# A change to a kernel

A Trainium2 kernel in raw Bass. Each change is traced through the code before it is run; then its result is given, and at the end why.

## The inputs

From the reference program:

~~~python
D_MODEL = 1024
BATCH = 1
SEQ = 256
DEPTH = 2
MLSTM_HEADS = 4
MLSTM_QK_DIM = 128
MLSTM_V_DIM = 256
MLSTM_CHUNK = 64
CONV_K = 4
SB_HEADS = 16
SB_HEAD_DIM = D_MODEL // SB_HEADS
Q_BLOCK = 128
N_EXPERTS = 64
TOP_K = 8
N_GROUPS = 8
TOPK_GROUPS = 4
EXPERT_FF = 128
SHARED_FF = 256
ROUTED_SCALE = 2.5
EPS = 1e-6
MLSTM_QK = MLSTM_HEADS * MLSTM_QK_DIM
MLSTM_V = MLSTM_HEADS * MLSTM_V_DIM
SB_WIDTH = SB_HEADS * SB_HEAD_DIM
IN_WIDTH = 2 * MLSTM_QK + 2 * MLSTM_V + 2 * MLSTM_HEADS + 3 * SB_WIDTH + 2 * D_MODEL
kernel_name = 'hybrid_mlstm_stickbreak_moe'
_drawn_inputs = setup_inputs
def setup_inputs(seed: int = 0) -> dict:
    key = jax.random.key(seed)
    ks = jax.random.split(key, 24)
    nrm = lambda k, shape, sc: jax.random.normal(k, shape, jnp.float32) * sc
    E, F, FS = N_EXPERTS, EXPERT_FF, SHARED_FF
    return {
        'x': nrm(ks[0], (BATCH, SEQ, D_MODEL), 1.0),
        'c': nrm(ks[1], (BATCH, D_MODEL), 1.0),
        'ada_w': nrm(ks[2], (DEPTH, D_MODEL, 6 * D_MODEL), 0.5 * D_MODEL ** -0.5),
        'ada_b': nrm(ks[3], (DEPTH, 6 * D_MODEL), 0.02),
        'norm1_w': 1.0 + nrm(ks[4], (DEPTH, D_MODEL), 0.05),
        'w_in': nrm(ks[5], (DEPTH, D_MODEL, IN_WIDTH), D_MODEL ** -0.5),
        'conv_w': nrm(ks[6], (DEPTH, CONV_K, 2 * MLSTM_QK), CONV_K ** -0.5),
        'conv_b': nrm(ks[7], (DEPTH, 2 * MLSTM_QK), 0.02),
        'm_igate_b': nrm(ks[8], (DEPTH, MLSTM_HEADS), 0.1),
        'm_fgate_b': 3.0 + nrm(ks[9], (DEPTH, MLSTM_HEADS), 0.5),
        'm_norm_w': 1.0 + nrm(ks[10], (DEPTH, MLSTM_V), 0.05),
        'w_proj_a': nrm(ks[11], (DEPTH, MLSTM_V, D_MODEL), MLSTM_V ** -0.5),
        'w_proj_b': nrm(ks[12], (DEPTH, SB_WIDTH, D_MODEL), SB_WIDTH ** -0.5),
        'w_out': nrm(ks[13], (DEPTH, D_MODEL, D_MODEL), D_MODEL ** -0.5),
        'norm2_w': 1.0 + nrm(ks[14], (DEPTH, D_MODEL), 0.05),
        'router_w': nrm(ks[15], (DEPTH, D_MODEL, E), D_MODEL ** -0.5),
        'router_b': nrm(ks[16], (DEPTH, E), 0.01),
        'w_gate': nrm(ks[17], (DEPTH, E, D_MODEL, F), D_MODEL ** -0.5),
        'w_up': nrm(ks[18], (DEPTH, E, D_MODEL, F), D_MODEL ** -0.5),
        'w_down': nrm(ks[19], (DEPTH, E, F, D_MODEL), F ** -0.5),
        'sh_gate': nrm(ks[20], (DEPTH, D_MODEL, FS), D_MODEL ** -0.5),
        'sh_up': nrm(ks[21], (DEPTH, D_MODEL, FS), D_MODEL ** -0.5),
        'sh_down': nrm(ks[22], (DEPTH, FS, D_MODEL), FS ** -0.5),
        'final_norm_w': 1.0 + nrm(ks[23], (D_MODEL,), 0.05),
    }
def setup_inputs(seed=0):
    import zlib
    import numpy as np
    out = dict(_drawn_inputs(seed))
    spreads = {}
    factors = {'conv_b': 4.56, 'm_igate_b': 64.0}
    for name, (base, spread) in spreads.items():
        noise = np.random.default_rng([zlib.crc32(name.encode()), seed]).standard_normal(out[name].shape)
        drawn = base * np.exp(spread * noise) if base else spread * noise
        out[name] = __import__('jax').numpy.asarray(drawn.astype(out[name].dtype))
    for name, factor in factors.items():
        out[name] = (out[name] * factor).astype(out[name].dtype)
    return out
~~~

## The kernel

This version passes the check below. Parts that the changes do not touch are left out, as marked.

~~~python
from contextlib import ExitStack
import concourse.bass as bass
from concourse import mybir
F32 = mybir.dt.float32
F32R = mybir.dt.float32r
ALU = mybir.AluOpType
ACT = mybir.ActivationFunctionType
AX = mybir.AxisListType
P = 128
EPS = 1e-6
ROUTED_SCALE = 2.5
TOP_K, TOPK_GROUPS, N_GROUPS = 8, 4, 8
RING = 4
AHEAD = RING - 1
MASKED = -1e30
# ... lines 16 to 23 stand in the diff
def hold(eng, sem):
    eng.sem_inc(sem, 1)
class Steps:
    def __init__(self, eng, sem, per_layer):
        self.eng, self.sem, self.per_layer = eng, sem, per_layer
# ... lines 29 to 38 stand in the diff
    _, T, D = x.shape
    L = ada_w.shape[0]
    TB, KB = T // P, D // P
    E, FF = w_gate.shape[1], w_gate.shape[3]
    H = m_igate_b.shape[1]
    QK = conv_w.shape[2] // (2 * H)
    V = w_proj_a.shape[1] // H
    DH = 64
    NPAIR = D // (2 * DH)
    NT = conv_w.shape[1]
    assert TB == 2 and KB == 8 and QK == P and V == 2 * P and FF == P and E % 4 == 0 and NPAIR == 8
    sizes = [H * QK, H * QK, H * V, H * V, H, H, D, D, D, D, D]
    MQ, MK, MV, MO, MI, MF, SQ, SK, SV, GA, GB = [sum(sizes[:i]) for i in range(11)]
# ... lines 52 to 57 stand in the diff
    g_sb = 0
    g_ml = g_sb + NPAIR // PAIRS_IT * SB_U // RING
# ... lines 60 to 65 left out
    with ExitStack() as ctx:
        def sb(name, shape, dt=F32):
            return ctx.enter_context(nc.sbuf_tensor(name, shape, dt))
        def sem(name):
            return ctx.enter_context(nc.semaphore(name))
        PS = ctx.enter_context(nc.psum_tensor("PS", [P, 8, 512], F32))
# ... lines 72 to 74 left out
        ada_raw = sb("ada_raw", [P, 2, 2 * D])
        ada_acc = sb("ada_acc", [P, 2 * D])
# ... lines 77 to 83 left out
        ga_sb = sb("ga_sb", [P, KB, T])
# ... lines 85 to 97 left out
        qk_hi = sb("qk_hi", [P, 2, T], F32R)
        qk_lo = sb("qk_lo", [P, 2, T], F32R)
# ... lines 100 to 104 left out
        qk_pad = sb("qk_pad", [P, 2, NT - 1 + T])
        conv = sb("conv", [P, 2, T])
# ... lines 107 to 119 left out
        cond = sb("cond", [P, KB])
# ... lines 121 to 153 left out
        lo_ready = sem("lo_ready")
        unit_used = sem("unit_used")
# ... lines 156 to 163 stand in the diff
        adan_used = sem("adan_used")
        g2_loaded = sem("g2_loaded")
# ... lines 166 to 174 left out
        acc_ready = sem("acc_ready")
        ada_red = sem("ada_red")
# ... lines 177 to 183 left out
        qkhi_ready = sem("qkhi_ready")
        qk_ready = sem("qk_ready")
# ... lines 186 to 199 left out
        g_evac = sem("g_evac")
        pad_ready = sem("pad_ready")
        conv_ready = sem("conv_ready")
# ... lines 203 to 237 left out
        pool_held, pe_held, dve_held = sem("pool_held"), sem("pe_held"), sem("dve_held")
        EV = E + 2
        ND = STEPS
# ... lines 241 to 244 left out
        def _(sp_e):
            sp_e.dma_start(x_sb[:], x.rearrange("o (t p) d -> p (o t) d", p=P)).then_inc(x_loaded, 16)
            def load(src, g, i, width=1024):
                sp_e.wait_ge(lo_ready, g * RING + i + 1)
                sp_e.dma_start(raw[:, i % RING, 0:width].rearrange("p (k n) -> p k n", n=src.shape[-1]),
                               src).then_inc(raw_loaded[i % RING], 16)
            def cols(w, l, col, n=P, k0=0, nk=KB):
                v = w[ds(l), :, ds(col, n)].rearrange("o (p k) n -> (o p) k n", k=KB)
                return v[:, k0:k0 + nk, :]
# ... lines 254 to 261 left out
            with sp_e.Fori(0, L) as l:
                g = l * GL
                load(cols(w_in, l, MI, 2 * H), g, 0, 2 * H * KB)
                with sp_e.Fori(0, NPAIR // PAIRS_IT) as it:
# ... lines 266 to 275 stand in the diff
                    load(cols(w_in, l, it * QK + MK), gi, 2)
                    load(cols(w_in, l, it * V + MV, V, 0, 4), gi, 3)
                    load(cols(w_in, l, it * V + MV, V, 4, 4), gi, 4)
# ... lines 279 to 313 left out
                load(shared_out(l, 1), g + g_post, 3)
            sp_e.wait_ge(out_ready, 1)
            sp_e.dma_start(out.rearrange("o (t p) d -> p (o t) d", p=P), x_sb[:]).then_inc(stored, 16)
# ... lines 317 to 322 stand in the diff
                ks[0] += 1
                ins.then_inc(consts, 1)
# ... lines 325 to 327 left out
            step(nc.gpsimd.affine_select(out=ident[:], in_=ident[:], compare_op=ALU.not_equal, fill=1.0,
                                         base=0, pattern=[[-1, P]], channel_multiplier=1))
# ... lines 330 to 333 left out
            step(nc.gpsimd.affine_select(out=f, in_=f, compare_op=ALU.is_gt, fill=MASKED,
                                         base=0, pattern=[[1, P]], channel_multiplier=-1))
# ... lines 336 to 338 left out
            step(nc.gpsimd.affine_select(out=f, in_=f, compare_op=ALU.is_ge, fill=0.0,
                                         base=0, pattern=[[-1, P]], channel_multiplier=1))
            step(nc.gpsimd.tensor_copy(negtri[:], f))
            step(nc.gpsimd.memset(head_sel[:], 0.0))
            step(nc.gpsimd.affine_select(out=head_sel[:], in_=head_sel[:], compare_op=ALU.not_equal, fill=1.0,
                                         base=0, pattern=[[-1, H], [0, P]], channel_multiplier=1))
# ... lines 345 to 358 stand in the diff
                load_small(par_rows[0:NT * KB, :], conv_w[ds(l)].rearrange("o t (b p) -> (o t b) p", p=P))
                load_small(par_rows[NT * KB:NT * KB + KB, :], conv_b[ds(l), :].rearrange("o (b p) -> (o b) p", p=P))
                load_small(par_rows[NT * KB + KB:NROW, :], m_norm_w[ds(l), :].rearrange("o (b p) -> (o b) p", p=P))
# ... lines 362 to 368 left out
                load_small(g1_sb[:], ada_b[ds(l), 2 * D:3 * D].to_broadcast([P, D]))
                load_small(rb[:], router_b[ds(l), :].to_broadcast([P, E]))
                assert len(small) == N_SMALL
# ... lines 372 to 396 stand in the diff
                    for s in range(2):
                        pool.wait_ge(hid_full, l * EV + it * EXP_IT + (2 * s + 2))
                        hold(pool, pool_held)
                        src = gates_dram[ds(it * EXP_IT + 2 * s, 2), :].rearrange("(o e) t -> o (e t)", o=1).to_broadcast([P, 2 * T])
                        pool.dma_start(gate_b[:, 2 * s:2 * s + 2, :].rearrange("p e t -> p (e t)"), src
                                       ).then_inc(gate_loaded[s], 16)
                    with pool.If_lt(pool.to_reg(l), L - 1):
                        pool.wait_ge(adan_used, l * 16 + it + 1)
                        hold(pool, pool_held)
                        nl = nc.s_assert_within(l + 1, 0, L - 1,
                                                skip_runtime_bounds_check_because="l < L - 1 in this branch")
# ... lines 408 to 413 stand in the diff
        @block.scalar
        def _(act):
            act.wait_ge(c_loaded, 16)
            nc.scalar.activation(c_sb[:, 1, :], c_sb[:, 0, :], ACT.Sigmoid).then_inc(sig_ready, 1)
            def split(g, i, width=1024):
                act.wait_ge(unit_used, g * RING + i + 1)
                act.wait_ge(raw_loaded[i % RING], (g + i // RING + 1) * 16)
                nc.scalar.activation(w_hi[:, i % RING, 0:width], raw[:, i % RING, 0:width], ACT.Copy
                                     ).then_inc(hi_ready, 1)
            def used(g, i):
                act.wait_ge(unit_used, g * RING + (i + 1 + RING))
# ... lines 425 to 430 left out
            def norm_hi(n):
                for b in range(4):
                    act.wait_ge(hf_ready, n * 4 + (b + 1))
                    nc.scalar.activation(h_hi[:, 2 * b:2 * b + 2, :], h_full[:, b % 2, :].rearrange(
                        "p (k t) -> p k t", t=T), ACT.Copy).then_inc(hhi_ready, 1)
            act.wait_ge(mix_added, 4)
            with act.Fori(0, L) as l:
# ... lines 438 to 451 left out
                with act.Fori(0, NPAIR // PAIRS_IT) as it:
                    gi = g + g_sb + it * (SB_U // RING)
                    pr = l * NPAIR + it * PAIRS_IT
                    def att_part(n):
# ... lines 456 to 459 left out
                        nc.scalar.activation(att_hi[:], att[:], ACT.Copy).then_inc(atthi_ready, 1)
                    def av_part(n, jj):
                        act.wait_ge(av_done, n + 1)
                        for a in range(2):
# ... lines 464 to 483 stand in the diff
                        nc.scalar.activation(zt[:], PS[:, 4 + 2 * (j % 2):6 + 2 * (j % 2), 0:CAUSAL], ACT.Abs
                                             ).then_inc(ln_ready, 1)
                        act.wait_ge(ln_ready, n * 3 + 1)
# ... lines 487 to 500 stand in the diff
                                     ).then_inc(mb_ready, 1)
# ... lines 502 to 510 left out
                with act.Fori(0, H) as it:
# ... lines 512 to 515 left out
                    used(gi, 2)
# ... lines 517 to 523 stand in the diff
                    nc.scalar.activation(v_hi[:, :, 0:V], PS[:, 1, :].rearrange("p (a v) -> p a v", v=V), ACT.Copy
# ... lines 525 to 538 stand in the diff
                                             accum_out=st[:, 3, t:t + 1]).then_inc(sq_ready, 1)
                    split(gi, 8 + AHEAD)
                    used(gi, 8)
                    nc.scalar.activation(gb_sb[:, ds(it * 2, 2), :], PS[:, 7, :].rearrange("p (a t) -> p a t", t=T),
                                         ACT.Copy).then_inc(g_evac, 1)
                    act.wait_ge(hmf_ready, n + 1)
                    nc.scalar.activation(hm_hi[:, ds(it * 2, 2), :], conv[:], ACT.Copy).then_inc(hmhi_ready, 1)
                with act.Fori(0, KB // 2) as it:
                    gi = g + g_pj + it * (PJ_U // RING)
                    for b in range(2):
# ... lines 549 to 557 left out
                        nc.scalar.activation(h_hi[:, ds(it * 2 + b), :], y1.rearrange("p (a t) -> p a t", a=1),
                                             ACT.Copy).then_inc(yhi_ready, 1)
# ... lines 560 to 568 left out
                def hidden(n, par, gi, i):
# ... lines 570 to 572 left out
                    nc.scalar.activation(hid_hi[:, par, :], conv[:, par, :], ACT.Copy).then_inc(hidhi_ready, 1)
# ... lines 574 to 584 left out
            act.wait_ge(mix_added, L * 8 + 4)
            norm_in(L * 2)
        @block.vector
        def _(dve):
            steps = Steps(dve, dve_step, ND)
# ... lines 590 to 596 stand in the diff
            dve.sem_inc(y_ready, 1)
            dve.sem_inc(hid_full, 3)
            dve.wait_ge(x_loaded, 16)
            dve.sem_inc(mix_added, 4)
            dve.wait_ge(sig_ready, 1)
            v.tensor_tensor(cond[:], c_sb[:, 0, :], c_sb[:, 1, :], ALU.mult).then_inc(row_v, 1)
            dve.wait_ge(row_v, 1)
            v.memset(ada_acc[:], 0.0).then_inc(row_v, 1)
            dve.wait_ge(row_v, 2)
            for k in range(KB):
                dve.wait_ge(ada0_loaded[k % 3], (k // 3 + 1) * 16)
# ... lines 608 to 614 stand in the diff
                v.tensor_tensor(w_lo[:, s, 0:width], raw[:, s, 0:width], w_hi[:, s, 0:width].bitcast(F32),
                                ALU.subtract).then_inc(lo_ready, 1)
            def used(g, i):
                dve.wait_ge(unit_used, g * RING + (i + 1 + RING))
# ... lines 619 to 634 left out
            def modulated(n, which):
# ... lines 636 to 645 left out
                def low(b):
                    dve.wait_ge(hhi_ready, n * 4 + b + 1)
                    v.tensor_tensor(h_lo[:, 2 * b:2 * b + 2, :], h_full[:, b % 2, :].rearrange("p (k t) -> p k t", t=T),
                                    h_hi[:, 2 * b:2 * b + 2, :].bitcast(F32), ALU.subtract).then_inc(h_ready, 1)
                full(0)
                for b in range(1, 4):
# ... lines 652 to 661 stand in the diff
                                            ALU.add, ALU.mult))
# ... lines 663 to 670 stand in the diff
                norm(l * 2)
                dve.wait_ge(par_t, l * 1 + 1)
                link(v.tensor_copy(par[:], PS[:, 6, 0:NROW]))
                dve.wait_ge(ada_red, l * 3 + 1)
# ... lines 675 to 689 left out
                v.tensor_tensor(r_e, r_b, r_f, ALU.add).then_inc(row_v, 1)
                dve.wait_ge(row_a, l * 3 + 3)
# ... lines 692 to 699 stand in the diff
                    pr = l * NPAIR + it * PAIRS_IT
                    def att_part(n):
                        dve.wait_ge(atthi_ready, n + 1)
                        v.tensor_tensor(att_lo[:], att[:], att_hi[:].bitcast(F32), ALU.subtract).then_inc(attlo_ready, 1)
                    def av_part(n, jj):
                        dve.wait_ge(hshi_ready, n * 2 + 2)
                        for a in range(2):
                            q = slice(a * DH, (a + 1) * DH)
                            ins = v.tensor_tensor(hs_lo[q, ds(jj), :], PS[q, 3:4, a * T:(a + 1) * T],
# ... lines 709 to 717 stand in the diff
                        v.tensor_tensor(qk_lo[:, 1, :], PS[:, 0, T:2 * T], qk_hi[:, 1, :].bitcast(F32),
# ... lines 719 to 732 stand in the diff
                        dve.wait_ge(sp_ready, n + 1)
# ... lines 734 to 747 stand in the diff
                              ).then_inc(cols_ready, 1)
                dve.wait_ge(ada_red, l * 3 + 2)
                v.tensor_tensor(ab[:, 1, 1, :], PS[:, 1, 64:64 + KB], bcol[:, 2, :], ALU.add).then_inc(cols_ready, 1)
# ... lines 751 to 758 stand in the diff
                    n = l * H + it
                    steps.at(l * ND + n_mid + it * N_HEAD)
                    split(gi, 1 + AHEAD)
# ... lines 762 to 789 stand in the diff
                    v.tensor_tensor(S_f[:, 0:T], PS[:, 3, 0:T], w_s0[:, ds(it), :].rearrange("p a t -> p (a t)"),
                                    ALU.mult)
                    v.tensor_tensor(S_f[:, T:CAUSAL], PS[:, 3, T:CAUSAL],
                                    w_s1[:, ds(it), :].rearrange("p a t -> p (a t)"), ALU.mult).then_inc(sf_ready, 1)
                    dve.wait_ge(shi_ready, n + 1)
                    v.tensor_tensor(S_lo, S_f, S_hi.bitcast(F32), ALU.subtract).then_inc(s_ready, 1)
# ... lines 796 to 807 left out
                    link(v.tensor_tensor(st[:, 6, :], st[:, 5, :], st[:, 2, :], ALU.mult))
                    for t in range(TB):
# ... lines 810 to 818 stand in the diff
                        ins = v.scalar_tensor_tensor(conv[:, b, :], PS[:, 6, b * T:(b + 1) * T],
                                                     par[:, ds(it * 2 + (NT * KB + KB + b))], mo_sb[:, b, :],
                                                     ALU.mult, ALU.mult)
                    ins.then_inc(hmf_ready, 1)
                    dve.wait_ge(hmhi_ready, n + 1)
                    v.tensor_tensor(hm_lo[:, ds(it * 2, 2), :], conv[:], hm_hi[:, ds(it * 2, 2), :].bitcast(F32),
                                    ALU.subtract).then_inc(hm_ready, 1)
# ... lines 826 to 833 stand in the diff
                v.tensor_tensor(g2_sb[:], PS[:, 0:2, :].rearrange("p a b -> p (a b)"), g2_sb[:], ALU.add
                                ).then_inc(g_ready, 1)
                n_ada = n_ml + steps.k
                with dve.Fori(0, KB // 2) as it:
                    gi = g + g_pj + it * (PJ_U // RING)
                    steps.at(l * ND + n_ada + it * 4)
                    for b in range(2):
# ... lines 841 to 848 left out
                        v.tensor_tensor(y1, y1, y2, ALU.add).then_inc(yf_ready, 1)
                        dve.wait_ge(yhi_ready, n + 1)
                        v.tensor_tensor(h_lo[:, ds(it * 2 + b), :], y1.rearrange("p (a t) -> p a t", a=1),
                                        h_hi[:, ds(it * 2 + b), :].bitcast(F32), ALU.subtract).then_inc(y_ready, 1)
                n_pj = n_ada + KB // 2 * 4
                steps.at(l * ND + n_pj)
                for i in range(8):
                    split(g + g_out, i + 1 + AHEAD, E * KB if i + 1 + AHEAD == 9 else 1024)
                    if i % 4 == 3:
                        used(g + g_out, i + 1)
                        h = i // 4
                        for t in range(TB):
                            bank = (6 if h == 0 else 0) + t
# ... lines 862 to 915 left out
                def hidden(n, par, gate):
# ... lines 917 to 923 left out
                    v.tensor_tensor(hid_lo[:, par, :], conv[:, par, :], hid_hi[:, par, :].bitcast(F32),
                                    ALU.subtract).then_inc(hid_ready, 1)
                split(g + g_out, 11 + AHEAD)
# ... lines 927 to 937 stand in the diff
                        split(gi, 3 * e + AHEAD)
                        split(gi, 3 * e + 1 + AHEAD)
                        if e % 2 == 0:
# ... lines 941 to 951 stand in the diff
                hidden(l * EV + (E + 1), 0, None)
                used(g + g_post, 3)
# ... lines 954 to 965 left out
            dve.wait_ge(par_loaded, (L * N_SMALL + 1) * 16)
# ... lines 967 to 971 left out
        def _(pe):
            mm = nc.tensor.matmul
            pe.sem_inc(unit_used, RING)
# ... lines 975 to 983 left out
            def feat_major(g, i, out, rhs=None):
                w = unit(g, i, P)
                rh, rl = rhs or (h_hi, h_lo)
                for k in range(KB):
                    ins = three(out, (w[0][:, k, :], w[1][:, k, :]), (rh[:, k, :], rl[:, k, :]), k == 0, k == KB - 1)
                ins.then_inc(unit_used, 1)
            def token_major(g, i, q):
                w = unit(g, i, V, 4)
                for t in range(TB):
                    for k in range(4):
                        kk = 4 * q + k
                        ins = three(PS[:, 1, t * V:(t + 1) * V],
                                    (h_hi[:, kk, t * P:(t + 1) * P], h_lo[:, kk, t * P:(t + 1) * P]),
                                    (w[0][:, k, :], w[1][:, k, :]), kk == 0 and t == 0, kk == KB - 1)
                ins.then_inc(unit_used, 1)
            def turn(n):
                for t in range(TB):
                    pe.wait_ge(xn_ready, n * 2 + (t + 1))
                    for k in range(KB):
                        col = (k % 2) * T + t * P
# ... lines 1004 to 1016 left out
            with pe.Fori(0, L) as l:
# ... lines 1018 to 1034 left out
                with pe.Fori(0, NPAIR // PAIRS_IT) as it:
                    gi = g + g_sb + it * (SB_U // RING)
                    pr = l * NPAIR + it * PAIRS_IT
                    def scores(n, j):
                        pe.wait_ge(qk_ready, l * (NPAIR + H) + (it * PAIRS_IT + j) + 1)
                        for a in range(2):
                            q = slice(a * DH, (a + 1) * DH)
                            bank = 4 + 2 * (j % 2) + a
# ... lines 1043 to 1049 left out
                    def sums(n, j):
                        pe.wait_ge(splo_ready, n + 1)
                        for a in range(2):
                            bank = 4 + 2 * (j % 2) + a
# ... lines 1054 to 1060 left out
                    def values(n, j):
                        pe.wait_ge(v_ready, l * NVAL + it * (PAIRS_IT // 2) + (j // 2 + 1))
                        pe.wait_ge(attlo_ready, n + 1)
                        f = slice(j % 2 * P, (j % 2 + 1) * P)
                        for a in range(2):
                            o = PS[:, 3, a * T:(a + 1) * T]
                            three(o, (sv_hi[:, 0, f], sv_lo[:, 0, f]),
                                  (att_hi[:, a, 0:T], att_lo[:, a, 0:T]), True, False)
                            ins = three(o[:, P:T], (sv_hi[:, 1, f], sv_lo[:, 1, f]),
# ... lines 1070 to 1087 stand in the diff
                    for t in range(TB):
                        nc.tensor.transpose(PS[:, 1, (r * TB + t) * H:(r * TB + t + 1) * H],
# ... lines 1090 to 1094 left out
                pe.wait_ge(acc_ready, l * 3 + 2)
                pe.wait_ge(cols_ready, l * 2 + 1)
                ones_cols(D, 64, 1)
                ones_rows(0, 4).then_inc(ada_red, 1)
                with pe.Fori(0, H) as it:
# ... lines 1100 to 1107 left out
                    pe.wait_ge(qk_ready, l * (NPAIR + H) + it + (NPAIR + 1))
# ... lines 1109 to 1114 left out
                    pe.wait_ge(v_ready, l * NVAL + it + (NPAIR // 2 + 1))
                    pe.wait_ge(s_ready, n + 2)
                    pe.wait_ge(g_ready, l * 2 + 1)
                    for t in range(TB):
                        for s in range(t + 1):
                            col = t * P if s == 0 else T
# ... lines 1121 to 1214 left out
~~~

## The check

Each version is built for the chip and then run in the instruction-level simulator with its race detector on. The run must end, and the outputs must be finite and agree with the reference within bounds. A version can fail by a data race, a semaphore race, a deadlock, NaN or inf, wrong values, a read of memory that it has not written, or a refusal by the build. The simulator fills memory that was never written with NaN and refuses most reads of bytes that still belong to an earlier tile.

## Change 1, to the kernel above

~~~diff
--- before.py
+++ after.py
@@ -16,8 +16,8 @@
 FAR = 3e38
 N_SMALL = 11
 N_CONST = 17
-N_HEAD = 23
-STEPS = 234
+N_HEAD = 22
+STEPS = 227
 LEXP = "natural_log_exp_and_others"
 def ds(i, n=1):
     return bass.ds(i, n)
@@ -29,10 +29,14 @@
         self.base, self.k = 0, 0
     def at(self, base):
         self.base, self.k = base, 0
-    def link(self, ins):
+    def count(self, ins):
         self.k += 1
         ins.then_inc(self.sem, 1)
-        self.eng.wait_ge(self.sem, self.base + self.k)
+    def wait_for(self, k):
+        self.eng.wait_ge(self.sem, self.base + k)
+    def link(self, ins):
+        self.count(ins)
+        self.wait_for(self.k)
 def trunk(nc, x, c, ada_w, ada_b, norm1_w, w_in, conv_w, conv_b, m_igate_b, m_fgate_b, m_norm_w,
           w_proj_a, w_proj_b, w_out, norm2_w, router_w, router_b, w_gate, w_up, w_down,
           sh_gate, sh_up, sh_down, final_norm_w, gates_dram, out):
@@ -52,6 +56,7 @@
     EG = E // N_GROUPS
     CAUSAL = T + P
     PAIRS_IT, SB_U = 4, 16
+    SBQ = [1, 4, 8, 12]
     ML_U = 8
     PJ_U = 4
     EXP_IT = 4
@@ -156,8 +161,9 @@
         x_loaded = sem("x_loaded")
         c_loaded = sem("c_loaded")
         par_loaded = sem("par_loaded")
-        ada_loaded = [sem("ada_loaded0"), sem("ada_loaded1")]
-        ada_used = sem("ada_used")
+        ada_loaded = sem("ada_loaded")
+        ada_summed = sem("ada_summed")
+        ada_zero = sem("ada_zero")
         ada0_loaded = [sem(f"ada0_loaded{i}") for i in range(3)]
         ada0_used = sem("ada0_used")
         adan_loaded = sem("adan_loaded")
@@ -266,10 +272,12 @@
                     gi = g + g_sb + it * (SB_U // RING)
                     col = it * (PAIRS_IT * P)
                     for j in range(PAIRS_IT):
-                        load(cols(w_in, l, col + (SQ + j * P)), gi, 4 * j + 1)
-                        load(cols(w_in, l, col + (SK + j * P)), gi, 4 * j + 2)
-                        load(cols(w_in, l, col + (SV + j // 2 * 2 * P), 2 * P, j % 2 * 4, 4), gi, 4 * j + 3)
-                        load(cols(w_in, l, col + (GA + j * P)), gi, 4 * j + 4)
+                        load(cols(w_in, l, col + (SQ + j * P)), gi, SBQ[j])
+                        load(cols(w_in, l, col + (SK + j * P)), gi, SBQ[j] + 1)
+                        load(cols(w_in, l, col + (SV + j // 2 * 2 * P), 2 * P, j % 2 * 4, 4), gi, SBQ[j] + 2)
+                        if j:
+                            load(cols(w_in, l, col + (GA + (j - 1) * P)), gi, SBQ[j] + 3)
+                    load(cols(w_in, l, col + (GA + (PAIRS_IT - 1) * P)), gi, SB_U)
                 with sp_e.Fori(0, H) as it:
                     gi = g + g_ml + it * (ML_U // RING)
                     load(cols(w_in, l, it * QK + MQ), gi, 1)
@@ -317,6 +325,7 @@
             sp_e.wait_ge(stored, 16)
         @block.gpsimd
         def _(pool):
+            pool.sem_inc(ada_summed, 2)
             pool.dma_start(c_sb[:, 0, :], c.rearrange("o (p k) -> (o p) k", k=KB)).then_inc(c_loaded, 16)
             ks = [0]
             def step(ins):
@@ -345,14 +354,33 @@
             step(nc.gpsimd.memset(v_lo[:].bitcast(F32), 0.0))
             step(nc.gpsimd.tensor_copy(v_hi[:, :, V:VA], ones[:, 0:4].rearrange("p (a b) -> p a b", b=2)))
             step(nc.gpsimd.memset(qk_pad[:], 0.0))
-            def load_ada(l, part, k, i, slot):
-                pool.wait_ge(ada_used, i + 1)
+            def ada_add(dst, src, k):
+                return nc.gpsimd.scalar_tensor_tensor(dst, src, cond[:, ds(k)], dst, ALU.mult, ALU.add)
+            def conditioning(l, part):
+                pool.wait_ge(ada_red, l * 3 + part)
                 hold(pool, pool_held)
-                pool.dma_start(ada_raw[:, slot, :],
-                               ada_w[ds(l), :, part * 2 * D:(part + 1) * 2 * D].rearrange(
-                                   "o (p k) n -> (o p) k n", k=KB)[:, ds(k), :]).then_inc(ada_loaded[slot], 16)
+                nc.gpsimd.memset(ada_acc[:], 0.0).then_inc(ada_zero, 1)
+                pool.wait_ge(ada_zero, l * 3 + part)
+                hold(pool, pool_held)
+                with pool.Fori(0, KB // 2) as it:
+                    n = l * KB + (part - 1) * (KB // 2) + it
+                    pool.wait_ge(ada_summed, n * 2 + 2)
+                    hold(pool, pool_held)
+                    for j in range(2):
+                        pool.dma_start(ada_raw[:, j, :],
+                                       ada_w[ds(l), :, part * 2 * D:(part + 1) * 2 * D].rearrange(
+                                           "o (p k) n -> (o p) k n", k=KB)[:, ds(it * 2 + j), :]).then_inc(ada_loaded, 16)
+                    pool.wait_ge(ada_loaded, n * 32 + 32)
+                    hold(pool, pool_held)
+                    for j in range(2):
+                        ada_add(ada_acc[:], ada_raw[:, j, :], it * 2 + j).then_inc(ada_summed, 1)
+                        pool.wait_ge(ada_summed, n * 2 + (j + 3))
+                        hold(pool, pool_held)
+                pool.sem_inc(acc_ready, 1)
             assert ks[0] == N_CONST, ks[0]
             with pool.Fori(0, L) as l:
+                pool.wait_ge(adan_used, l * 16 + 1)
+                pool.sem_inc(acc_ready, 1)
                 small = []
                 def load_small(dst, src):
                     small.append(pool.dma_start(dst, src).then_inc(par_loaded, 16))
@@ -372,25 +400,22 @@
                 pool.wait_ge(mix_added, l * 8 + 4)
                 hold(pool, pool_held)
                 pool.dma_start(g2_sb[:], ada_b[ds(l), 5 * D:6 * D].to_broadcast([P, D])).then_inc(g2_loaded, 16)
-                pool.wait_ge(adan_used, l * 16 + 1)
-                hold(pool, pool_held)
-                with pool.Fori(0, NPAIR // PAIRS_IT) as it:
-                    for j in range(PAIRS_IT):
-                        load_ada(l, 1, it * PAIRS_IT + j, l * (2 * KB) + it * PAIRS_IT + j, j % 2)
+                conditioning(l, 1)
                 pool.wait_ge(w_ready, l * (2 * H) + 2 * H)
                 hold(pool, pool_held)
                 for w in (w_s0[:, :, 0:P], w_s1):
                     nc.gpsimd.affine_select(out=w, in_=w, compare_op=ALU.is_ge, fill=0.0, base=0,
                                             pattern=[[0, H], [1, P]], channel_multiplier=-1).then_inc(w_masked, 1)
-                with pool.Fori(0, H) as it:
-                    for j in range(2):
-                        load_ada(l, 2, it * 2 + j, l * (2 * KB) + KB + it * 2 + j, j)
+                conditioning(l, 2)
                 pool.wait_ge(gT_ready, l * 1 + 1)
                 hold(pool, pool_held)
                 pool.dma_start(gates_dram, gT).then_inc(gT_stored, 16)
                 pool.wait_ge(gT_stored, l * 16 + 16)
                 hold(pool, pool_held)
-                pool.wait_ge(ada_used, l * (2 * KB) + (2 * KB + 2))
+                pool.wait_ge(ada_red, l * 3 + 3)
+                hold(pool, pool_held)
+                nc.gpsimd.memset(ada_acc[:], 0.0).then_inc(ada_zero, 1)
+                pool.wait_ge(ada_zero, l * 3 + 3)
                 hold(pool, pool_held)
                 with pool.Fori(0, 2) as half, pool.Fori(0, KB) as k:
                     it = half * KB + k
@@ -408,6 +433,9 @@
                         pool.dma_start(ada_raw[:, 0, 0:D],
                                        ada_w[ds(nl), :, ds(half * D, D)].rearrange(
                                            "o (p k) n -> (o p) k n", k=KB)[:, ds(k), :]).then_inc(adan_loaded, 16)
+                        pool.wait_ge(adan_loaded, (l * 16 + it + 1) * 16)
+                        hold(pool, pool_held)
+                        ada_add(ada_acc[:, ds(half * D, D)], ada_raw[:, 0, 0:D], k).then_inc(adan_used, 1)
             pool.wait_ge(mix_added, L * 8 + 4)
             pool.dma_start(g1_sb[:], final_norm_w.rearrange("(o d) -> o d", o=1).to_broadcast([P, D])
                            ).then_inc(par_loaded, 16)
@@ -464,20 +492,24 @@
                             q = slice(a * DH, (a + 1) * DH)
                             nc.scalar.activation(hs_hi[q, ds(jj), :],
                                                  PS[q, 3:4, a * T:(a + 1) * T], ACT.Copy).then_inc(hshi_ready, 1)
+                    def ga_part(i, jj, bank=2):
+                        split(gi, i + AHEAD)
+                        used(gi, i)
+                        nc.scalar.activation(ga_sb[:, ds(jj), :], PS[:, bank:bank + 1, 0:T], ACT.Copy).then_inc(g_evac, 1)
                     for j in range(PAIRS_IT):
-                        n = pr + j
-                        split(gi, 4 * j + 1 + AHEAD)
-                        split(gi, 4 * j + 2 + AHEAD)
-                        used(gi, 4 * j + 2)
+                        n, u = pr + j, SBQ[j]
+                        split(gi, u + AHEAD)
+                        split(gi, u + 1 + AHEAD)
+                        used(gi, u + 1)
                         nc.scalar.activation(qk_hi[:, 0, :], PS[:, 0, 0:T], ACT.Copy, scale=DH ** -0.5
                                              ).then_inc(qkhi_ready, 1)
                         nc.scalar.activation(qk_hi[:, 1, :], PS[:, 0, T:2 * T], ACT.Copy).then_inc(qkhi_ready, 1)
                         if j:
                             par2 = (j - 1) % 2
                             att_part(n - 1)
-                        split(gi, 4 * j + 3 + AHEAD)
+                        split(gi, u + 2 + AHEAD)
                         if j % 2:
-                            used(gi, 4 * j + 3)
+                            used(gi, u + 2)
                             nc.scalar.activation(sv_hi[:].rearrange("p a b -> p (a b)"), PS[:, 1, :], ACT.Copy
                                                  ).then_inc(vhi_ready, 1)
                         act.wait_ge(z_done, n + 1)
@@ -487,14 +519,12 @@
                         nc.scalar.activation(zt[:], zt[:], ACT.Exp, scale=-1.0).then_inc(ln_ready, 1)
                         act.wait_ge(ln_ready, n * 3 + 2)
                         nc.scalar.activation(zt[:], zt[:], ACT.Ln, bias=1.0).then_inc(ln_ready, 1)
-                        split(gi, 4 * j + 4 + AHEAD)
-                        used(gi, 4 * j + 4)
-                        nc.scalar.activation(ga_sb[:, ds(it * PAIRS_IT + j), :], PS[:, 2:3, 0:T], ACT.Copy
-                                             ).then_inc(g_evac, 1)
                         if j:
+                            ga_part(u + 3, it * PAIRS_IT + (j - 1))
                             av_part(n - 1, it * PAIRS_IT + (j - 1))
                     par2 = (PAIRS_IT - 1) % 2
                     att_part(pr + (PAIRS_IT - 1))
+                    ga_part(SB_U, it * PAIRS_IT + (PAIRS_IT - 1), 0)
                     av_part(pr + (PAIRS_IT - 1), it * PAIRS_IT + (PAIRS_IT - 1))
                 act.wait_ge(rows_t, l * 1 + 1)
                 nc.scalar.activation(M_sb[:].rearrange("p (a b) t -> p a (b t)", a=2), PS[:, 6:8, :], ACT.Copy
@@ -517,7 +547,6 @@
                     nc.scalar.activation(qk_pad[:, :, NT - 1:NT - 1 + T], PS[:, 0, :].rearrange(
                         "p (a t) -> p a t", t=T), ACT.Copy).then_inc(pad_ready, 1)
                     split(gi, 3 + AHEAD)
-                    split(gi, 4 + AHEAD)
                     act.wait_ge(conv_ready, n + 1)
                     nc.scalar.activation(sig[:], conv[:], ACT.Sigmoid).then_inc(sig_ready, 1)
                     used(gi, 4)
@@ -525,14 +554,15 @@
                                          ).then_inc(vhi_ready, 1)
                     act.wait_ge(qkf_ready, n + 1)
                     nc.scalar.activation(qk_hi[:], conv[:], ACT.Copy).then_inc(qkhi_ready, 1)
+                    split(gi, 4 + AHEAD)
                     split(gi, 5 + AHEAD)
                     act.wait_ge(sf_ready, n + 1)
                     nc.scalar.activation(S_hi, S_f, ACT.Copy).then_inc(shi_ready, 1)
                     split(gi, 6 + AHEAD)
+                    split(gi, 7 + AHEAD)
                     used(gi, 6)
                     nc.scalar.activation(mo_sb[:], PS[:, 2, :].rearrange("p (a t) -> p a t", t=T), ACT.Sigmoid
                                          ).then_inc(sigo_ready, 1)
-                    split(gi, 7 + AHEAD)
                     act.wait_ge(r_ready, n + 1)
                     for t in range(TB):
                         nc.scalar.activation(hmn[:, t, :], PS[:, 4 + t, 0:V], ACT.Square, scale=st[:, 2, t:t + 1],
@@ -590,7 +620,6 @@
             link = steps.link
             v = nc.vector
             dve.sem_inc(lo_ready, RING)
-            dve.sem_inc(adan_used, 1)
             dve.sem_inc(s_ready, 1)
             dve.sem_inc(yf_ready, 2)
             dve.sem_inc(hm_ready, 1)
@@ -608,7 +637,7 @@
                 v.scalar_tensor_tensor(ada_acc[:], ada0_raw[k % 3], cond[:, k:k + 1], ada_acc[:], ALU.mult, ALU.add
                                        ).then_inc(ada0_used, 1)
                 dve.wait_ge(ada0_used, k + 1)
-            dve.sem_inc(ada_used, 2)
+            dve.sem_inc(adan_used, 1)
             def split(g, i, width=1024):
                 dve.wait_ge(hi_ready, g * RING + i + 1)
                 s = i % RING
@@ -652,10 +681,6 @@
                     full(b)
                     low(b - 1)
                 low(3)
-            def ada_add(k, slot, loaded):
-                dve.wait_ge(ada_loaded[slot], loaded)
-                v.scalar_tensor_tensor(ada_acc[:], ada_raw[:, slot, :], cond[:, k], ada_acc[:], ALU.mult, ALU.add
-                                       ).then_inc(ada_used, 1)
             def factor(which, cols):
                 link(v.tensor_tensor(ab[:, which, 0, :], cols, bcol[:, 2 * which + 1, :], ALU.add))
                 link(v.scalar_tensor_tensor(ab[:, which, 0, :], ab[:, which, 0, :], 1.0, nw[:, which, :],
@@ -663,8 +688,6 @@
             with dve.Fori(0, L) as l:
                 g = l * GL
                 steps.at(l * ND)
-                dve.wait_ge(adan_used, l * 16 + 1)
-                dve.sem_inc(acc_ready, 1)
                 split(g, 0, 2 * H * KB)
                 split(g, 1)
                 split(g, 2)
@@ -692,8 +715,6 @@
                 for r, src in enumerate((r_i, r_f, r_e)):
                     ins = v.tensor_copy(row_keep[r], src)
                 ins.then_inc(row_v, 1)
-                link(v.memset(ada_acc[:], 0.0))
-                hold(dve, dve_held)
                 n_head = steps.k
                 with dve.Fori(0, NPAIR // PAIRS_IT) as it:
                     gi = g + g_sb + it * (SB_U // RING)
@@ -709,9 +730,9 @@
                                                   hs_hi[q, ds(jj), :].bitcast(F32), ALU.subtract)
                         ins.then_inc(hs_ready, 1)
                     for j in range(PAIRS_IT):
-                        n = pr + j
-                        split(gi, 4 * j + 1 + AHEAD)
-                        split(gi, 4 * j + 2 + AHEAD)
+                        n, u = pr + j, SBQ[j]
+                        split(gi, u + AHEAD)
+                        split(gi, u + 1 + AHEAD)
                         dve.wait_ge(qkhi_ready, l * (2 * NPAIR + H) + (it * (2 * PAIRS_IT) + 2 * j) + 2)
                         v.scalar_tensor_tensor(qk_lo[:, 0, :], PS[:, 0, 0:T], DH ** -0.5, qk_hi[:, 0, :].bitcast(F32),
                                                ALU.mult, ALU.subtract)
@@ -719,14 +740,12 @@
                                         ALU.subtract).then_inc(qk_ready, 1)
                         if j:
                             att_part(n - 1)
-                        split(gi, 4 * j + 3 + AHEAD)
+                        split(gi, u + 2 + AHEAD)
                         if j % 2:
                             dve.wait_ge(vhi_ready, l * NVAL + it * (PAIRS_IT // 2) + (j // 2 + 1))
                             v.tensor_tensor(sv_lo[:].rearrange("p a b -> p (a b)"), PS[:, 1, :],
                                             sv_hi[:].rearrange("p a b -> p (a b)").bitcast(F32),
                                             ALU.subtract).then_inc(v_ready, 1)
-                        dve.wait_ge(ada_used, l * (2 * KB) + 2 + (it * PAIRS_IT + j))
-                        ada_add(ds(it * PAIRS_IT + j), j % 2, (l * 8 + it * 2 + (j // 2 + 1)) * 16)
                         dve.wait_ge(ln_ready, n * 3 + 3)
                         v.scalar_tensor_tensor(sp[:], PS[:, 4 + 2 * (j % 2):6 + 2 * (j % 2), 0:CAUSAL], 0.0, zt[:],
                                                ALU.max, ALU.add).then_inc(sp_ready, 1)
@@ -734,14 +753,13 @@
                         v.tensor_copy(sp_hi[:], sp[:]).then_inc(sphi_ready, 1)
                         dve.wait_ge(sphi_ready, n + 1)
                         v.tensor_tensor(sp_lo[:], sp[:], sp_hi[:].bitcast(F32), ALU.subtract).then_inc(splo_ready, 1)
-                        split(gi, 4 * j + 4 + AHEAD)
                         if j:
+                            split(gi, u + 3 + AHEAD)
                             av_part(n - 1, it * PAIRS_IT + (j - 1))
                     att_part(pr + (PAIRS_IT - 1))
+                    split(gi, SB_U + AHEAD)
                     av_part(pr + (PAIRS_IT - 1), it * PAIRS_IT + (PAIRS_IT - 1))
                 steps.at(l * ND + n_head)
-                dve.wait_ge(ada_used, l * (2 * KB) + (KB + 2))
-                dve.sem_inc(acc_ready, 1)
                 dve.wait_ge(rows_t, l * 1 + 1)
                 v.tensor_copy(ucol[:], PS[:, 1, 0:TB * H].rearrange("p (a h) -> p a h", h=H))
                 v.tensor_copy(emcol[:], PS[:, 1, TB * H:2 * TB * H].rearrange("p (a h) -> p a h", h=H)
@@ -751,8 +769,6 @@
                 v.tensor_tensor(g1_sb[:], PS[:, 4:6, :].rearrange("p a b -> p (a b)"), g1_sb[:], ALU.add
                                 ).then_inc(g_ready, 1)
                 dve.wait_ge(cols_ready, l * 2 + 2)
-                link(v.memset(ada_acc[:], 0.0))
-                hold(dve, dve_held)
                 n_mid = n_head + steps.k
                 with dve.Fori(0, H) as it:
                     gi = g + g_ml + it * (ML_U // RING)
@@ -762,28 +778,33 @@
                     split(gi, 2 + AHEAD)
                     dve.wait_ge(hm_ready, n + 1)
                     dve.wait_ge(pad_ready, n + 1)
+                    base_conv = steps.k
                     def tap(a, j):
                         return par[:, ds(it + (j * KB + a * H))]
-                    for a in range(2):
-                        link(v.tensor_scalar(conv[:, a, :], qk_pad[:, a, 0:T], tap(a, 0), tap(a, NT),
-                                             ALU.mult, ALU.add))
-                        for j in range(1, NT):
-                            ins = v.scalar_tensor_tensor(conv[:, a, :], qk_pad[:, a, j:j + T], tap(a, j),
-                                                         conv[:, a, :], ALU.mult, ALU.add)
-                            if a == 0 or j < NT - 1:
-                                link(ins)
+                    for j in range(NT):
+                        for a in range(2):
+                            if j == 0:
+                                ins = v.tensor_scalar(conv[:, a, :], qk_pad[:, a, 0:T], tap(a, 0), tap(a, NT),
+                                                      ALU.mult, ALU.add)
+                            else:
+                                steps.wait_for(base_conv + 2 * j - 1 + a)
+                                ins = v.scalar_tensor_tensor(conv[:, a, :], qk_pad[:, a, j:j + T], tap(a, j),
+                                                             conv[:, a, :], ALU.mult, ALU.add)
+                            if j < NT - 1:
+                                steps.count(ins)
                     ins.then_inc(conv_ready, 1)
                     split(gi, 3 + AHEAD)
-                    split(gi, 4 + AHEAD)
+                    dve.wait_ge(conv_ready, n + 1)
                     dve.wait_ge(sig_ready, n + 2)
                     link(v.scalar_tensor_tensor(conv[:, 0, :], conv[:, 0, :], QK ** -0.5, sig[:, 0, :],
                                                 ALU.mult, ALU.mult))
                     v.tensor_tensor(conv[:, 1, :], conv[:, 1, :], sig[:, 1, :], ALU.mult).then_inc(qkf_ready, 1)
+                    dve.wait_ge(qkhi_ready, l * (2 * NPAIR + H) + it + (2 * NPAIR + 1))
+                    v.tensor_tensor(qk_lo[:], conv[:], qk_hi[:].bitcast(F32), ALU.subtract).then_inc(qk_ready, 1)
                     dve.wait_ge(vhi_ready, l * NVAL + it + (NPAIR // 2 + 1))
                     v.tensor_tensor(v_lo[:, :, 0:V], PS[:, 1, :].rearrange("p (a v) -> p a v", v=V),
                                     v_hi[:, :, 0:V].bitcast(F32), ALU.subtract).then_inc(v_ready, 1)
-                    dve.wait_ge(qkhi_ready, l * (2 * NPAIR + H) + it + (2 * NPAIR + 1))
-                    v.tensor_tensor(qk_lo[:], conv[:], qk_hi[:].bitcast(F32), ALU.subtract).then_inc(qk_ready, 1)
+                    split(gi, 4 + AHEAD)
                     split(gi, 5 + AHEAD)
                     dve.wait_ge(s_done, n + 1)
                     dve.wait_ge(w_masked, l * 2 + 2)
@@ -810,9 +831,6 @@
                         v.tensor_scalar(hmn[:, t, :], PS[:, 4 + t, 0:V], st[:, 6, t:t + 1], None, ALU.mult
                                         ).then_inc(hmn_ready, 1)
                     split(gi, 8 + AHEAD)
-                    for b in range(2):
-                        dve.wait_ge(ada_used, l * (2 * KB) + (KB + 2 + b) + it * 2)
-                        ada_add(ds(it * 2 + b), b, (l * 8 + 4 + it + 1) * 16)
                     dve.wait_ge(hmt_done, n + 1)
                     dve.wait_ge(sigo_ready, n + 1)
                     for b in range(2):
@@ -826,8 +844,6 @@
                     assert steps.k == N_HEAD, steps.k
                 n_ml = n_mid + H * N_HEAD
                 steps.at(l * ND + n_ml)
-                dve.wait_ge(ada_used, l * (2 * KB) + (2 * KB + 2))
-                dve.sem_inc(acc_ready, 1)
                 dve.wait_ge(ada_red, l * 3 + 3)
                 factor(1, PS[:, 3, 0:KB])
                 dve.wait_ge(g2_loaded, l * 16 + 16)
@@ -927,11 +943,8 @@
                 hidden(l * EV, 1, None)
                 dve.wait_ge(gt_done, l * 1 + 1)
                 v.tensor_copy(gT, PS[0:E, 5, 0:T]).then_inc(gT_ready, 1)
-                link(v.memset(ada_acc[:], 0.0))
-                hold(dve, dve_held)
                 n_moe = n_pj + steps.k
-                with dve.Fori(0, 2) as half, dve.Fori(0, KB) as k:
-                    it = half * KB + k
+                with dve.Fori(0, E // EXP_IT) as it:
                     gi = g + g_moe + it * 3
                     steps.at(l * ND + n_moe + it * EXP_IT)
                     for e in range(EXP_IT):
@@ -941,11 +954,6 @@
                             dve.wait_ge(gate_loaded[e // 2], (l * (E // EXP_IT) + it + 1) * 16)
                         hidden(l * EV + it * EXP_IT + (e + 1), e % 2, e)
                         split(gi, 3 * e + 2 + AHEAD)
-                    with dve.If_lt(dve.to_reg(l), L - 1):
-                        dve.wait_ge(adan_loaded, (l * 16 + it + 1) * 16)
-                        dve.wait_ge(adan_used, l * 16 + it + 1)
-                        v.scalar_tensor_tensor(ada_acc[:, ds(half * D, D)], ada_raw[:, 0, 0:D], cond[:, ds(k)],
-                                               ada_acc[:, ds(half * D, D)], ALU.mult, ALU.add).then_inc(adan_used, 1)
                 n_post = n_moe + E
                 steps.at(l * ND + n_post)
                 split(g + g_post, AHEAD)
@@ -1070,18 +1078,20 @@
                                         (att_hi[:, a, T:CAUSAL], att_lo[:, a, T:CAUSAL]), False, True)
                         ins.then_inc(av_done, 1)
                     for j in range(PAIRS_IT):
-                        n = pr + j
-                        feat_major(gi, 4 * j + 1, PS[:, 0, 0:T])
-                        feat_major(gi, 4 * j + 2, PS[:, 0, T:2 * T])
+                        n, u = pr + j, SBQ[j]
+                        feat_major(gi, u, PS[:, 0, 0:T])
+                        feat_major(gi, u + 1, PS[:, 0, T:2 * T])
                         if j:
                             sums(n - 1, j - 1)
-                        token_major(gi, 4 * j + 3, j % 2)
+                        token_major(gi, u + 2, j % 2)
                         scores(n, j)
-                        feat_major(gi, 4 * j + 4, PS[:, 2, 0:T])
                         if j:
+                            feat_major(gi, u + 3, PS[:, 2, 0:T])
                             values(n - 1, j - 1)
                     sums(pr + (PAIRS_IT - 1), PAIRS_IT - 1)
+                    feat_major(gi, SB_U, PS[:, 0, 0:T])
                     values(pr + (PAIRS_IT - 1), PAIRS_IT - 1)
+                    pe.wait_ge(g_evac, l * (NPAIR + H) + (it * PAIRS_IT + PAIRS_IT))
                 pe.wait_ge(row_v, l * 3 + 5)
                 hold(pe, pe_held)
                 for r, row in enumerate((0, 2)):
~~~

### Trace

1. Hunks in order.
 - `N_HEAD` 23→22, `STEPS` 234→227. `Steps` gains `count`/`wait_for`. `SBQ = [1, 4, 8, 12]`.
 - Semaphores: `ada_loaded` (now single), `ada_summed`, `ada_zero`; `ada_used` goes.
 - SP: pair units renumbered, GA load of pair j-1 follows pair j, the last is unit 16.
 - Pool: `ada_add` and `conditioning` accumulate `ada_acc`; `acc_ready` moves to Pool; the next layer's adds sit in the MoE loop.
 - ACT: `ga_part` later, the last from bank 0; head splits 7 and 10 move.
 - DVE: ada work removed; conv taps interleaved; `qk_lo` before `v_lo`; MoE loop flattened.
 - PE: GA unit order, bank 0 for unit 16, a `g_evac` wait.

2. Step constants. The old conv made 4 links for a=0 and 3 for a=1, so 7. The new one counts 2 each at j=0,1,2, so 6, giving N_HEAD 22. STEPS loses 4 heads × 1 and three `link(v.memset(ada_acc...` calls, so 7: 227. Bases follow from `steps.k`, and both constants agree.

3. Conv waits: `steps.wait_for(base_conv + 2 * j - 1 + a)`. With base b: j=0 raises b to b+1, b+2. At j=1, a=0 waits b+1 (tap 0 of a=0) and a=1 waits b+2. At j=2 the waits are b+3, b+4; at j=3, b+5, b+6. Each is exactly the preceding write of the same half. Is an early wait met by a different increment? All increments come from DVE, whose queue the Trainium skill's PSUM page gives as strict FIFO, so the k-th increment belongs to the k-th counted instruction. The last a=0 write has no increment; the a=1 write behind it raises `conv_ready`, and DVE now has `dve.wait_ge(conv_ready, n + 1)` before reading `conv`. ACT waits the same value. The next `link` waits b+7, matching `k`. The earlier first write of `conv[:, 1, :]` still follows `hm_ready`. Closed.

4. Pair units. Loads: j=0 → 1,2,3; j=1 → 4,5,6 and GA0 7; j=2 → 8,9,10 and GA1 11; j=3 → 12,13,14 and GA2 15; then GA3 16. PE consumes `u`, `u+1`, `u+2`, then `u+3` if j, then `SB_U`: the same order. ACT splits: 4,5,6; 7,8,9,10; 11 to 14; 15 to 18; 19. DVE: the same list. The next trip begins at 4 of the next `gi`, which is 20. No gap or repeat. `ga_sb` index `it*4 + j-1` matches the column `GA + (j-1)*P`.

5. Does a GA unit overwrite bank 2 before its evacuation? Unit 11 needs its split, ACT's first split of j=2, issued after `ga_part(7)` on a strict FIFO; DVE's low part waits on that `hi_ready`, and PE needs the low part. Unit 15 is likewise behind `ga_part(11)`. Unit 7 of the next trip lies behind the earlier trip's ACT work. Closed.

6. Bank 0 for unit 16. Its last readers are `qk_hi` (ACT) and `qk_lo` (DVE) of j=3. PE's `scores(n, 3)` waits on `qk_ready`, raised after `qk_lo`, which waited on both `qkhi_ready` increments. That precedes unit 16 on PE. Afterwards the next trip's unit 1 writes bank 0: PE waits `g_evac` at l*12 + it*4 + 4. `g_evac` gets 8 from pairs and 4 from heads per layer, so l=0, it=0 gives 4 and it=1 gives 8; l=1, it=0 gives 16, all exactly the evacuations including the last. While ACT reads bank 0, PE writes bank 3 only. No collision.

7. Could the last pair deadlock? ACT: `att_part`, split 19 (needs unit 15 used), `used(16)`. PE: `sums`, unit 16, `values`, `g_evac` wait. Unit 16's split is ACT/DVE `u+1+AHEAD` at j=3, already past. DVE: `attlo`, split 19, `av_part`. PE `values` needs `attlo_ready`, which DVE gives before split 19. No cycle. At j=1, `values` of pair 0 needs `v_ready` 1, produced earlier in DVE's j=1. Closed.

8. Head splits. ACT order is 4,5,6, sigmoid, v_hi, qk_hi, 7,8, S_hi, 9,10, mo, 11; still ascending. Split 10 waits `unit_used` g*4+11, the value `used(gi, 6)` waits for as well, so it adds no new dependence on PE. DVE does 7 after `qk_lo` and `v_lo`, which need only ACT's earlier work. PE lines 1100 to 1107 are left out, but a demand for unit 7 cannot block `qk_hi`, which needs only conv; `v_hi` needs unit 4, split before. No cycle visible.

9. Pool sums. `ada_summed` starts at 2. l=0, part 1, it=0: n=0, wait 2; two DMAs give 32; wait 32; add j=0 → 3, wait 3; add j=1 → 4, wait 4. it=1: n=1, waits 4, 64, 5, 6. Part 2 begins at n=4 with wait 10; layer 1 at n=8 with wait 18; last n=15 waits 32, 512, 33, 34. Does sharing `ada_loaded` between two DMAs in flight bite, as the Trainium skill's DMA page warns? The wait is for both transfers' full 32, and the next pair is issued only after both adds. Closed.

10. `ada_zero` per layer: 1, 2, 3, with waits l*3+1, +2, +3. Each memset waits `ada_red` l*3+part, after PE's reduction. `acc_ready` per layer: layer start, end of part 1, end of part 2, each after completed adds; PE waits l*3+2 for the second. DVE's three increments are all deleted, so the counts match.

11. First bytes: `cond` and part 0 of `ada_acc` come from DVE, which raises `adan_used` only after `dve.wait_ge(ada0_used, k + 1)` for k=7. Pool waits `adan_used` ≥ 1 before `acc_ready` and any read. MoE, l=0: it=0 waits 1, loads slot 0, waits `adan_loaded` 16, adds → 2; it=15 → 17, which is what layer 1 waits for. Halves 0 and 1 cover columns 0 to 2047. The two incrementing engines are ordered by that first wait.

12. Pool order: start → small loads → conditioning 1 (needs `ada_red` 1, from the start's `acc_ready`) → `w_ready` → mask → conditioning 2 (needs `ada_red` 2, from `acc_ready` 2) → `gT_ready` → `ada_red` 3. PE and DVE need only Pool work already done at each point. No cycle.

13. Removed DVE holds: `cols_ready` now stands directly before a `Fori`; ACT's printed `act.wait_ge(mix_added, 4)` stands likewise. The following loop's data waits are its own. Is the Pool operation legal? All operands are SBUF fp32 with a [P, 1] scalar, and no PSUM. The Trainium skill does not list `scalar_tensor_tensor` for this engine, so a small build doubt remains. The order across Q7 cores is supplied by the waits.

14. Weighing: no fault was found. The riskiest new access is GA3 in bank 0, closed by `pe.wait_ge(g_evac, ...)` behind it and `qk_ready` before it; next comes the Pool accumulation, closed by the `ada_summed` and `ada_red` waits. The forecast is a pass, with the residual risk in the build accepting the Pool instruction and in unprinted PE lines.

Verdict before the run: it passes the check (chance of passing: 80 in 100).

### Result

The version was refused by the build.

~~~text
ValueError: I-847: Engine Pool is invalid for TensorScalarPtr instruction. Must be DVE. A scalar_tensor_tensor runs only on the Vector engine (DVE), and the compiler refuses the program. Use nc.vector.scalar_tensor_tensor
  line 326, in trunk: @block.gpsimd
  line 403, in _: conditioning(l, 1)
  line 376, in conditioning: ada_add(ada_acc[:], ada_raw[:, j, :], it * 2 + j).then_inc(ada_summed, 1)
  line 358, in ada_add: return nc.gpsimd.scalar_tensor_tensor(dst, src, cond[:, ds(k)], dst, ALU.mult, ALU.add)
~~~

## Trying a fix

The build refuses the `nc.gpsimd.scalar_tensor_tensor` in `ada_add`: the message allows that instruction on DVE only. The call chain names `conditioning(l, 1)`, the first of two users. The MoE loop's call would meet the same refusal. Change 1 moved this sum from DVE to Pool with the instruction unchanged; step 13 called its legality only a small doubt. A repair that leaves the sum on Pool has to form `src * cond + dst` from instructions that Pool runs. The Trainium skill's GPSIMD page describes `TENSOR_TENSOR` there, so a multiply by the broadcast `cond` column in place in `ada_raw`, then an add, keeps the sum on Pool. The add reads the product, so a completion wait must stand between them. Each layer before the last makes 16 conditioning and 16 MoE products, hence `l * (4 * KB)`. Mending the helper cures both users.

~~~diff
--- before.py
+++ after.py
@@ -165,4 +165,5 @@
         ada_summed = sem("ada_summed")
         ada_zero = sem("ada_zero")
+        ada_scaled = sem("ada_scaled")
         ada0_loaded = [sem(f"ada0_loaded{i}") for i in range(3)]
         ada0_used = sem("ada0_used")
@@ -355,6 +356,10 @@
             step(nc.gpsimd.tensor_copy(v_hi[:, :, V:VA], ones[:, 0:4].rearrange("p (a b) -> p a b", b=2)))
             step(nc.gpsimd.memset(qk_pad[:], 0.0))
-            def ada_add(dst, src, k):
-                return nc.gpsimd.scalar_tensor_tensor(dst, src, cond[:, ds(k)], dst, ALU.mult, ALU.add)
+            def ada_add(dst, src, k, scaled):
+                nc.gpsimd.tensor_tensor(src, src, cond[:, ds(k)].to_broadcast([P, src.shape[-1]]), ALU.mult
+                                        ).then_inc(ada_scaled, 1)
+                pool.wait_ge(ada_scaled, scaled)
+                hold(pool, pool_held)
+                return nc.gpsimd.tensor_tensor(dst, dst, src, ALU.add)
             def conditioning(l, part):
                 pool.wait_ge(ada_red, l * 3 + part)
@@ -374,5 +379,6 @@
                     hold(pool, pool_held)
                     for j in range(2):
-                        ada_add(ada_acc[:], ada_raw[:, j, :], it * 2 + j).then_inc(ada_summed, 1)
+                        ada_add(ada_acc[:], ada_raw[:, j, :], it * 2 + j,
+                                l * (4 * KB) + it * 2 + ((part - 1) * KB + j + 1)).then_inc(ada_summed, 1)
                         pool.wait_ge(ada_summed, n * 2 + (j + 3))
                         hold(pool, pool_held)
@@ -436,5 +442,6 @@
                         pool.wait_ge(adan_loaded, (l * 16 + it + 1) * 16)
                         hold(pool, pool_held)
-                        ada_add(ada_acc[:, ds(half * D, D)], ada_raw[:, 0, 0:D], k).then_inc(adan_used, 1)
+                        ada_add(ada_acc[:, ds(half * D, D)], ada_raw[:, 0, 0:D], k,
+                                l * (4 * KB) + it + (2 * KB + 1)).then_inc(adan_used, 1)
             pool.wait_ge(mix_added, L * 8 + 4)
             pool.dma_start(g1_sb[:], final_norm_w.rearrange("(o d) -> o d", o=1).to_broadcast([P, D])
~~~

Both users now issue only elementwise multiplies and adds on Pool. The `ada_scaled` targets are 1 to 8, 9 to 16 and 17 to 32 in layer 0, then 33 to 48 in layer 1. The existing `ada_summed` and `adan_used` waits still guard reuse of `ada_raw`. New risks are the broadcast operand and one more semaphore. The refusal also hid every simulated ordering of the change, which weighs more. Chance of passing: 72 in 100.

The patched version passed the check.

The run confirms that the build accepts Pool `tensor_tensor` with the broadcast `cond` operand, and that the change then passes; the patched version was not run on a chip. The patch cures the fault for the check and keeps the accumulation on Pool. It gives up the multiply and add in one instruction and the unscaled bytes in `ada_raw`, and adds one wait per product. No other printed place needs mending. The `ada_scaled` wait was not tested alone.

## Why change 1 failed

The rule, which the build states here for this opcode, is that the engine an instruction is issued on must accept its opcode, whatever its operands are. Before the change the same accumulation was `v.scalar_tensor_tensor` with `v = nc.vector`, and that engine protected it. Shapes and semaphore values play no part in the refusal.

On a chip. The build refuses this version, so no program exists and nothing reaches a chip.

The trace in hindsight. Step 13 met the right place and let it go with "a small build doubt remains". It tested operands and memory (SBUF, fp32, a [P, 1] scalar, no PSUM) and did not test whether the opcode itself exists on this engine. Step 14 then called bank 0 the riskiest access and kept the instruction as residual risk.

The printed code gave the warning. The old `ada_add` used `v.scalar_tensor_tensor`, and the change moved that opcode to `nc.gpsimd`, where the printed Pool lines of the kernel before the change compute only with `memset`, `affine_select` and `tensor_copy`.

Step 13 also closed the removed holds by likeness to the scalar engine's `act.wait_ge(mix_added, 4)` before a `Fori`. That is a likeness to another engine's loop and not a proof, though the patched version passed with those holds removed. The counts in steps 2, 6 and 9 hold on recounting: 227, 12 per layer, and 32, 512, 33, 34.

To carry over. When a change moves an instruction to another engine, check that this exact opcode is accepted there, apart from whether its operands and memory are legal. A `scalar_tensor_tensor` on Pool is refused by the build, while an fp32 `tensor_tensor` multiply or add is accepted.
